# A change to a kernel

A Trainium2 kernel in raw Bass. Each change is traced through the code before it is run; then its result is given, and at the end why.

## The inputs

From the reference program:

~~~python
D_MODEL = 1024
BATCH = 1
SEQ = 512
DEPTH = 2
HEAD_DIM = 64
N_GROUPS = D_MODEL // HEAD_DIM
N_MEM_HEADS = 4
N_MIX_HEADS = N_GROUPS - N_MEM_HEADS
D_MIX = N_MIX_HEADS * HEAD_DIM
D_MEM = N_MEM_HEADS * HEAD_DIM
CHUNK = 128
Q_BLOCK = 128
N_MEM_TOKENS = 256
D_FF = 4 * D_MODEL
N_A_LAYERS = DEPTH - DEPTH // 2
N_B_LAYERS = DEPTH // 2
DN_ALPHA = (2 * DEPTH) ** 0.25
DN_BETA = (8 * DEPTH) ** -0.25
LN_EPS = 1e-5
kernel_name = "yoco_gmlp_fox_memory_hybrid"
_drawn_inputs = setup_inputs
def setup_inputs(seed: int = 0) -> dict:
    key = jax.random.key(seed)
    ks = jax.random.split(key, 20)
    f32 = jnp.float32
    d = D_MODEL
    nrm = lambda k, shp: jax.random.normal(k, shp, f32)
    x = nrm(ks[0], (BATCH, SEQ, d))
    mem = nrm(ks[1], (BATCH, N_MEM_TOKENS, d))
    a_w_in = nrm(ks[2], (N_A_LAYERS, d, 2 * D_MIX + D_MEM)) * d ** -0.5
    a_sgu_ln_g = 1.0 + 0.02 * nrm(ks[3], (N_A_LAYERS, D_MIX))
    a_sgu_ln_b = 0.02 * nrm(ks[4], (N_A_LAYERS, D_MIX))
    a_w_s = nrm(ks[5], (N_A_LAYERS, N_MIX_HEADS, CHUNK, CHUNK)) * (0.5 * CHUNK ** -0.5)
    a_b_s = 1.0 + 0.02 * nrm(ks[6], (N_A_LAYERS, N_MIX_HEADS, CHUNK))
    kv_wk = nrm(ks[7], (d, D_MIX)) * d ** -0.5
    kv_wv = nrm(ks[8], (d, D_MIX)) * d ** -0.5 * DN_BETA
    kv_wf = nrm(ks[9], (d, N_MIX_HEADS)) * d ** -0.5
    kv_w = jnp.concatenate([kv_wk, kv_wv, kv_wf], axis=-1)
    kv_b_f = jnp.linspace(1.0, 6.0, N_MIX_HEADS, dtype=f32) + 0.01 * nrm(ks[10], (N_MIX_HEADS,))
    b_w_q = nrm(ks[11], (N_B_LAYERS, d, D_MIX + D_MEM)) * d ** -0.5
    mk = nrm(ks[12], (DEPTH, d, D_MEM)) * d ** -0.5
    mv = nrm(ks[13], (DEPTH, d, D_MEM)) * d ** -0.5 * DN_BETA
    mem_w_kv = jnp.concatenate([mk, mv], axis=-1)
    w_o = nrm(ks[14], (DEPTH, D_MIX + D_MEM, d)) * (D_MIX + D_MEM) ** -0.5 * DN_BETA
    ln_g = 1.0 + 0.02 * nrm(ks[15], (DEPTH, 2, d))
    ln_b = 0.02 * nrm(ks[16], (DEPTH, 2, d))
    w_up = nrm(ks[17], (DEPTH, d, D_FF)) * d ** -0.5
    w_down = nrm(ks[18], (DEPTH, D_FF, d)) * D_FF ** -0.5 * DN_BETA
    return {"x": x, "mem": mem, "a_w_in": a_w_in, "a_sgu_ln_g": a_sgu_ln_g,
            "a_sgu_ln_b": a_sgu_ln_b, "a_w_s": a_w_s, "a_b_s": a_b_s,
            "kv_w": kv_w, "kv_b_f": kv_b_f, "b_w_q": b_w_q, "mem_w_kv": mem_w_kv,
            "w_o": w_o, "ln_g": ln_g, "ln_b": ln_b, "w_up": w_up, "w_down": w_down}
def setup_inputs(seed=0):
    import zlib
    import numpy as np
    out = dict(_drawn_inputs(seed))
    spreads = {}
    factors = {'mem': 4.469, 'a_sgu_ln_g': 28.711, 'a_sgu_ln_b': 29.714, 'a_b_s': 8.0, 'mem_w_kv': 3.627}
    for name, (base, spread) in spreads.items():
        noise = np.random.default_rng([zlib.crc32(name.encode()), seed]).standard_normal(out[name].shape)
        drawn = base * np.exp(spread * noise) if base else spread * noise
        out[name] = __import__('jax').numpy.asarray(drawn.astype(out[name].dtype))
    for name, factor in factors.items():
        out[name] = (out[name] * factor).astype(out[name].dtype)
    return out
~~~

## The kernel

This version passes the check below. Parts that the changes do not touch are left out, as marked.

~~~python
from contextlib import ExitStack
import concourse.bass as bass
from concourse import mybir
from concourse.alu_op_type import AluOpType as ALU
ACT = mybir.ActivationFunctionType
AX = mybir.AxisListType
F32 = mybir.dt.float32
F32R = mybir.dt.float32r
P = 128
HALF = P // 2
MASKED = -1.0e37
LN_EPS = 1e-5
class Pos:
    def __init__(self, base, trip=None, step=0):
        self.base, self.trip, self.step = base, trip, step
    def at(self, off=0, mul=1):
        n = self.base * mul + off
        return n if self.trip is None else self.trip * (self.step * mul) + n
    def half(self, off=0):
        n = (self.base + off) // 2
        return n if self.trip is None else self.trip * (self.step // 2) + n
    def plus(self, off):
        return Pos(self.base + off, self.trip, self.step)
    def times(self, mul, off=0):
        return Pos(self.base * mul + off, self.trip, self.step * mul)
    @property
    def slot(self):
        return self.base % 2
# ... lines 29 to 31 left out
def trunk_kernel(nc, x, mem, a_w_in, a_sgu_ln_g, a_sgu_ln_b, a_w_s, a_b_s, kv_w, kv_b_f, b_w_q,
                 mem_w_kv, w_o, ln_g, ln_b, w_up, w_down, out):
    _, T, D = x.shape
    M = mem.shape[1]
    KT = D // P
    TT = T // P
    MT = M // P
    HEADS = a_w_s.shape[1]
    PAIRS = HEADS // 2
    DMIX = HEADS * HALF
    MEMPAIRS = (D - DMIX) // P
    FF = w_up.shape[2]
    FT = FF // P // 2
    SCALE = float(HALF) ** -0.5
    ALPHA = float(2 * w_up.shape[0]) ** 0.25
    assert (T, D, M, HEADS, FF) == (512, 1024, 256, 12, 4096) and a_w_s.shape[2] == P
# ... lines 48 to 57 left out
    B_BQ, G_BQ = 94, 84
# ... lines 59 to 72 left out
    Q_MEM, Q_AQ, Q_BQ = [0, 4], 2, 6
    ctx = ExitStack()
    with ctx:
# ... lines 76 to 80 left out
        def put(name, shape, dtype, offset=None):
            size = 4
            for n in shape[1:]:
                size *= n
            if offset is None:
                offset = base[0]
                base[0] += (size + 63) // 64 * 64
            assert offset + size <= nc.sbuf_usable_end, (name, offset + size)
            return nc.alloc_sbuf_tensor_at(name, shape, dtype, offset=offset)
        K1 = 1024
        X0 = base[0]
        x_hi = put("x_hi", [P, KT, T], F32R)
        x_lo = put("x_lo", [P, KT, T], F32R)
# ... lines 94 to 97 left out
        mk_twice = put("mk_twice", [P, 2 * MEMPAIRS, M], F32R)
        mk_rest = put("mk_rest", [P, 2 * MEMPAIRS, M], F32R)
        mv_hi = put("mv_hi", [P, MT, MEMPAIRS * P], F32R)
        mv_lo = put("mv_lo", [P, MT, MEMPAIRS * P], F32R)
        ident = put("ident", [P, P], F32)
# ... lines 103 to 108 left out
        par = put("par", [P, 64], F32)
        neg_max = put("neg_max", [P, 16], F32)
        row_sum = put("row_sum", [P, 16], F32)
        inv_sum = put("inv_sum", [P, 16], F32)
        sgu_stats = put("sgu_stats", [P, TT, PAIRS // 2, 6], F32)
        sgu_mv = put("sgu_mv", [P, TT, 2], F32)
# ... lines 115 to 122 stand in the diff
        top = base[0] + (128 - base[0]) % 512
        mix_hi = put("mix_hi", [P, KT, T], F32R, top)
        mix_lo = put("mix_lo", [P, KT, T], F32R, top + 16 * K1)
        qm = put("qm", [P, 2 * MEMPAIRS, T], F32R, top + 32 * K1)
        A0 = top + 40 * K1
        u_t = put("u_t", [P, PAIRS, T], F32, A0)
# ... lines 129 to 133 left out
        ws_hi = put("ws_hi", [P, HEADS, P], F32R, A0 + 46 * K1)
        ws_lo = put("ws_lo", [P, HEADS, P], F32R, A0 + 52 * K1)
        bs_raw = put("bs_raw", [P, HEADS, P], F32, A0 + 6 * K1)
        bs_rows = put("bs_rows", [P, HEADS, P], F32R, A0 + 58 * K1)
# ... lines 138 to 143 left out
        ws_raw = put("ws_raw", [P, HEADS, P], F32, top + 24 * K1)
# ... lines 145 to 162 left out
        f_log = put("f_log", [P, TT, HEADS], F32, B0 + 28 * K1)
        f_abs = put("f_abs", [P, TT, HEADS], F32, B0 + 28 * K1 + 192)
        f_neg = put("f_neg", [P, TT, HEADS], F32, B0 + 28 * K1 + 384)
        f_exp = put("f_exp", [P, TT, HEADS], F32, B0 + 28 * K1 + 576)
        f_ln = put("f_ln", [P, TT, HEADS], F32, B0 + 28 * K1 + 768)
        f_sp = put("f_sp", [P, TT, HEADS], F32, B0 + 28 * K1 + 960)
        f_turned = put("f_turned", [P, T], F32, A0 + 4 * K1)
# ... lines 170 to 205 left out
        tr = [psum("tr0"), psum("tr1")]
        pv = [psum("pv0"), psum("pv1")]
        rows_of = [sc, tr, pv, proj]
        mem_bank = [[tr[0], tr[1], sc[0], sc[1]], [tr[1], tr[0], tr[1], tr[0]]]
        x_bank = [pv[0], pv[1], sc[0], sc[1]]
        stat = [sc, pv]
# ... lines 212 to 237 left out
        wf_hi_ready, wf_ready = sem("wf_hi_ready"), sem("wf_ready")
        q_copied, lf_ones, tri_set = sem("q_copied"), sem("lf_ones"), sem("tri_set")
        f_done, f_out, lf_zeroed, f_step, f_act, cum_done = sem("f_done"), sem("f_out"), sem("lf_zeroed"), sem("f_step"), sem("f_act"), sem("cum_done")
# ... lines 241 to 271 left out
        def tokens(h):
            return slice(h * HT, (h + 1) * HT)
# ... lines 274 to 301 left out
        def values_bank(s):
            return sc[1] if s is not None and double(s) else pv[0]
        def own_rows(head):
            return slice(head * HALF, (head + 1) * HALF)
# ... lines 306 to 309 left out
        def turned_places(s, u):
            head, i, n = u // TT, u % TT, keys(s, u)
            here = slice(i * P, (i + 1) * P)
# ... lines 313 to 326 left out
        def _(sp):
# ... lines 328 to 355 left out
            for c in range(MEMPAIRS):
# ... lines 357 to 366 left out
            for c in range(MEMPAIRS):
                load(Pos(B_BQ + c), cols(b_w_q[0], DMIX + c * P))
# ... lines 369 to 378 left out
            for t in range(TT):
                for c in range(1 if t == TT - 1 else 2):
                    half = slice(c * D // 2, (c + 1) * D // 2)
# ... lines 382 to 385 left out
        def _(pe):
            def products(target, terms, start=True, stop=True):
                for n, (lhs, rhs) in enumerate(terms):
                    last = pe.matmul(target, lhs, rhs, start=start and n == 0,
                                     stop=stop and n == len(terms) - 1)
                return last
# ... lines 392 to 394 left out
            def project(b, g, hi, lo, columns=T, order=range(KT), ready=None, parts=(0, KT),
                        start=True, stop=True):
                bank = proj[g.slot]
                for n in range(*parts):
# ... lines 399 to 405 left out
                    last = products(bank[:, 0:columns], block_terms(b, k, hi[:, k], lo[:, k]),
# ... lines 407 to 409 left out
            def project_part(b, g, hi, lo, h, order=range(KT), parts=(0, KT), start=True, stop=True):
                own = tokens(h)
                for n in range(*parts):
# ... lines 413 to 417 left out
                    last = products(proj[g.slot][:, 0:HT], block_terms(b, k, hi[:, k, own], lo[:, k, own]),
# ... lines 419 to 423 left out
            def turned(bank, pieces):
                at = 0
                for piece in pieces:
                    rows, n = piece.shape[0], piece.shape[-1]
                    last = pe.transpose(bank[0:n, at:at + rows], piece, ident[0:rows, 0:rows])
                    at += rows
                return last
            def transposes(t, pieces):
                wait(pe, tr_free, t.at(-1))
                turned(tr[t.slot], pieces).then_inc(tr_done, 1)
# ... lines 434 to 445 left out
            def memory_values(layer):
                for c in range(2, 4):
                    g = Pos(G_MEM[layer][c])
                    pe.wait_ge(proj_free[g.slot], g.half(2))
                transposes(Pos(T_MV[layer]), [v_tmp[:, c, m * P:(m + 1) * P] for m in range(MT) for c in range(2)])
            def scores(s, u):
                head, i, n = u // TT, u % TT, keys(s, u) * P
                here = slice(i * P, (i + 1) * P)
                wait(pe, exp_done, s.at(u - 1, 8))
                bank = sc[u % 2]
                if fox(s):
# ... lines 457 to 466 left out
                    products(bank[:, 0:n], [(qc[:, c, head, here], kc[:, c, head, 0:n])], stop=False)
                    last = products(bank[:, 0:n], [(qs[:, c, head, here], ks[:, c, head, 0:n])], start=False)
                elif double(s):
                    if u == 0:
                        for q in range(MEMPAIRS):
                            pe.wait_ge(proj_free[q], (G_BQ + q) // 2 + 1)
                    for own in (2 * head, 2 * head + 1):
                        last = products(bank[:, own % 2 * M:(own % 2 + 1) * M],
                                        [(qm[:, own, here], mk_rest[:, own, :]), (qm[:, own, here], mk_twice[:, own, :])])
                else:
                    own = step_kind(s).at(head, 2)
                    if u == 0 and s.base == STEP_A:
                        for q in range(MEMPAIRS):
                            pe.wait_ge(proj_free[q], (G_AQ + q) // 2 + 1)
                    last = products(bank[:, 0:n], [(qm[:, own, here], mk_rest[:, own, :]), (qm[:, own, here], mk_twice[:, own, :])])
# ... lines 482 to 486 left out
            def attend_pair(s, pair):
# ... lines 488 to 490 left out
                own = slice(pair * P, (pair + 1) * P)
                for head in range(2):
                    if pair == 0 and head == 1:
                        pe.wait_ge(f_step, 1)
                    for j in range(MT):
                        vh, vl = mv_hi[:, j, own], mv_lo[:, j, own]
                        last = products(pv[head][:, :], [(vh, ph[:, head, j, :]), (vh, pl[:, head, j, :]), (vl, ph[:, head, j, :])],
                                        j == 0, j == MT - 1)
                last.then_inc(pv_done, 1)
            def attend(s, head):
# ... lines 501 to 509 left out
                for j in range(tiles):
                    seen = slice(j * P if fox(s) else 0, T)
# ... lines 512 to 516 left out
                    last = products(pv[head][:, seen], [(vh, ph), (vh, pl), (vl, ph)], j == 0, j == tiles - 1)
                last.then_inc(pv_done, 1)
            def turn_values(s, j):
# ... lines 520 to 525 left out
                for t in range(TT):
                    last = pe.transpose(values_bank(s)[:, t * P:(t + 1) * P], v_tmp[:, g.slot, t * P:(t + 1) * P], ident[:, :])
                last.then_inc(vt_done, 1)
            def pair_step(s, b=None, g=None, values=None, extra=None):
                at = [0, 5, 7] if s.base in (STEP_A, STEP_B) else [0, 3, 6]
                at += [8, 11, 14, 16, 18, 19, 21, 24]
                def filler(n):
                    if b is not None:
                        c = at[n] // KT
                        project(b.plus(c), g.plus(c), x_hi, x_lo, parts=(at[n] - c * KT, at[n + 1] - c * KT))
# ... lines 536 to 546 left out
                attend(s, 0)
                turn(s, 6)
                filler(8)
                turn(s, 7)
                if s.base == STEP_B:
                    cumulate()
                filler(9)
# ... lines 554 to 560 stand in the diff
                    wh, wl = weights(u)
                    if k == 0 and h == 0:
                        pe.wait_ge(w_split, u.at(1))
                        wait(pe, proj_free[q.slot], q.half())
                    pe.wait_ge(x_hi_ready, KT * (2 * n + 1 + h) + k + 1)
                    products(proj[q.slot][:, own], [(wh[:, k], x_hi[:, k, own]), (wl[:, k], x_hi[:, k, own])], k == 0, False)
                def low(c, k, h):
                    (u, q), own = blocks[c], tokens(h)
                    pe.wait_ge(x_ready, KT * (2 * n + 1 + h) + k + 1)
                    last = products(proj[q.slot][:, own], [(weights(u)[0][:, k], x_lo[:, k, own])], False, k == KT - 1)
                    if k == KT - 1 and h:
                        last.then_inc(w_used, 1)
                for c in range(2):
                    for k in range(KT):
                        high(c, k, 0)
                        if between and (c, k) in between:
                            between[c, k]()
                    for k in range(KT if not between else 0):
                        low(c, k, 0)
# ... lines 580 to 585 stand in the diff
                        high(1, k, 1)
                    if k >= 2:
                        low(0, k - 2, 1)
                        if k >= 3:
                            low(1, k - 3, 1)
                low(1, KT - 1, 1)
# ... lines 592 to 626 left out
            def shift_sum(n):
                pe.wait_ge(shift_ready, n + 1)
                products(sc[0][:, :], [(ones_r[:, :], shift_in[:, :])]).then_inc(shift_done, 1)
            def layer_sums(n, h, early):
                g = part_g(n, h, KT - 1)
                for bank, adds, sums, done, count, last_tile in (
# ... lines 633 to 638 left out
                    part = (sums if early else last_tile)[:, tokens(h)]
                    for t in range(TT // 2):
                        last = pe.matmul(bank[:, t:t + 1], part[:, t * P:(t + 1) * P], ones_f[:, 0:1],
                                         start=early and t == 0, stop=not early, skip_group_check=True)
                    if not early:
                        last.then_inc(stat_done, 1)
            def layer_spread(n, h):
                for q, column in enumerate((ln_rstd, ln_move)):
                    pe.wait_ge(ln_step, 5 * (2 * n + h) + 4 + q)
                    for t in range(TT // 2):
                        one = column[:, 2 * h + t:2 * h + t + 1]
                        last = pe.transpose(stat[h][q][:, t * P:(t + 1) * P], one.broadcast_to([P, P]), ident[:, :])
                    last.then_inc(spread_done, 1)
            def turn_residual(t):
                for n in range(2):
                    for q in range(4):
                        pe.matmul(rows_of[t][n][:, q * P:(q + 1) * P], x32[:, 4 * n + q, t * P:(t + 1) * P], ident[:, :],
                                  start=q == 0, stop=False, is_transpose=True, skip_group_check=True)
            def row_terms(k, t, n):
                hi, lo = down_parts(k)
                own, part = slice(t * P, (t + 1) * P), slice(n * T, (n + 1) * T)
                return [(h_hi[:, k, own], hi[:, part]), (h_hi[:, k, own], lo[:, part]), (h_lo[:, k, own], hi[:, part])]
            def row_products(k, t, n, stop=False):
                for m, (lhs, rhs) in enumerate(row_terms(k, t, n)):
                    last = pe.matmul(rows_of[t][n][:, :], lhs, rhs, start=False, stop=stop and m == 2, skip_group_check=True)
# ... lines 664 to 687 left out
            def feed_forward(layer):
                for half in range(2):
                    b, g = Pos(B_UP[layer][half]), Pos(G_UP[layer][half])
                    if half:
                        for c in range(2):
                            project(b.plus(c), g.plus(c), x_hi, x_lo)
# ... lines 694 to 699 left out
                    elif layer:
                        project_two(b, g, 2, {(0, 1): lambda: layer_sums(2, 1, True), (0, 4): lambda: layer_sums(2, 1, False),
                                              (1, 3): lambda: layer_spread(2, 1)})
                    else:
                        project_two(b, g, 0)
                    first = 2 if half else 4
                    for c in range(2, first):
                        project(b.plus(c), g.plus(c), x_hi, x_lo)
                    with pe.Fori(0, (FT - first) // 2) as i:
                        for c in range(first, first + 2):
                            project(Pos(b.base + c, i, 2), Pos(g.base + c, i, 2), x_hi, x_lo)
# ... lines 711 to 744 left out
            def spatial_gate():
                pe.wait_ge(exp_done, 16)
                pe.wait_ge(bs_ready, 1)
                for j in range(PAIRS):
                    both = slice(2 * j, 2 * j + 2)
                    for c in range(2):
                        wait(pe, sgu_gated, 2 * (j - 1) + c + 1)
                        twice = bs_rows[0:64, both].rearrange("p (a h) t -> p a (h t)", a=1).broadcast_to([64, 2, 2 * P])
                        products(sc[c][:, :].rearrange("p (a x) -> p a x", a=2), [(ones_r[0:64, :], twice)], stop=False)
                        pe.wait_ge(z_ready, j + 1)
                        for n in range(2):
                            own = sc[c][:, n * 2 * P:(n + 1) * 2 * P]
                            zh, zl = z_hi[:, j % 2, 2 * c + n], z_lo[:, j % 2, 2 * c + n]
                            last = products(own, [(zh, ws_hi[:, both]), (zh, ws_lo[:, both]), (zl, ws_hi[:, both])], start=False, stop=n == 1)
                        last.then_inc(sgu_done, 1)
# ... lines 760 to 776 stand in the diff
                pe.wait_ge(f_step, 5)
                pe.wait_ge(tri_set, 2)
                pe.wait_ge(exp_done, 8 * STEP_B + 7)
                for t in range(TT):
                    span = tri_r[:, 0:T - t * P]
                    last = products(sc[0][:, t * P:T], [(lf_hi[:, t], span), (lf_lo[:, t], span)],
                                    t == 0, t == TT - 1)
# ... lines 784 to 796 left out
            project(Pos(B_AV), Pos(G_AV), x_hi, x_lo, ready=lambda k: pe.wait_ge(x_ready, k + 1))
            memory_values(0)
            with pe.Fori(0, PAIRS // 2 - 1) as i:
                for c in range(2):
                    project(Pos(B_AV + 1 + c, i, 2), Pos(G_AV + 1 + c, i, 2), x_hi, x_lo)
                    turn_v(Pos(T_AV + c, i, 2), Pos(G_AV + c, i, 2))
            for c in range(PAIRS - 1, PAIRS + 1):
                project(Pos(B_AV + c), Pos(G_AV + c), x_hi, x_lo)
# ... lines 805 to 808 left out
            for n in range(4):
                project(Pos(B_AQ + 1), Pos(G_AQ + 1), x_hi, x_lo, parts=(2 * n, 2 * n + 2))
# ... lines 811 to 820 left out
                layer_sums(n, 1, True)
                memory_projection(1, first, (2, 5))
                layer_sums(n, 1, False)
                memory_projection(1, first, (5, KT))
                memory_projection(1, first + 1, (0, 1))
                layer_spread(n, 1)
                memory_projection(1, first + 1, (1, KT))
# ... lines 828 to 835 stand in the diff
            pair_step(Pos(STEP_B), Pos(B_FOX), Pos(G_FOX), values=Pos(0))
            with pe.Fori(0, 2) as i:
                for j in range(2):
                    pair_step(Pos(STEP_FOX + j, i, 2), Pos(B_FOX + 3 * (j + 1), i, 6),
                              Pos(G_FOX + 3 * (j + 1), i, 6), values=Pos(j + 1, i, 2))
            pair_step(Pos(7), Pos(B_FOX + 15), Pos(G_FOX + 15), values=Pos(5))
            pair_step(Pos(STEP_LAST), extra={0: [(0, 0)], 1: [(0, 1)], 2: [(0, 2)], 3: [(0, 3)], 4: [(1, 0)], 5: [(0, 4)], 6: [(1, 1)],
# ... lines 843 to 848 left out
        def _(act):
            def prepare(b):
                if b.trip is None and b.base >= B_DN[1][1] + 2 * KT:
                    return
                act.wait_ge(w_landed[b.slot], b.half(2) * 16)
                wait(act, w_used, space(b))
                act.copy(weights(b)[0], w_raw[:, b.slot]).then_inc(w_hi_ready, 1)
            def prepare_row(k):
# ... lines 857 to 862 left out
                act.copy(down_parts(k)[0], w_raw[:, b.slot].rearrange("p k n -> p (k n)")).then_inc(w_hi_ready, 1)
            def turned_hi(t, target, source=None):
                act.wait_ge(tr_done, t.at(1))
                act.copy(target, tr[t.slot][:, :] if source is None else source).then_inc(tr_hi, 1)
            def halves(b, g, own, other=None, scale=1.0):
                act.wait_ge(w_used, b.at(1))
                n = own[0].shape[-1]
                for head, target in enumerate(other or ()):
                    act.activation(target, proj[g.slot][own_rows(head), 0:n], ACT.Copy, scale=scale)
                for head, target in enumerate(own):
                    last = act.activation(target, proj[g.slot][own_rows(head), 0:n], ACT.Copy, scale=scale)
                last.then_inc(qk_hi, 1)
            def plain(b, g, target, function=ACT.Copy):
                act.wait_ge(w_used, b.at(1))
                act.activation(target, proj[g.slot][:, 0:target.shape[-1]], function).then_inc(proj_free[g.slot], 1)
# ... lines 878 to 887 left out
            def memory_queries(b, g, c):
                halves(b, g, [qm[own_rows(head), 2 * c + head, :] for head in range(2)], scale=SCALE)
            def memory_values(layer):
                turned_hi(Pos(T_MV[layer]), mv_hi[:, :, :], tr[T_MV[layer] % 2][:, :].rearrange("p (m c) -> p m c", m=MT))
            def exponentials(s, u):
# ... lines 893 to 896 left out
                if double(s):
                    for head in range(2):
                        own, column = slice(head * M, (head + 1) * M), slice(2 * u + head, 2 * u + head + 1)
# ... lines 900 to 905 left out
            def turned_probs(s, u):
                n, t = keys(s, u), tr_index(s, u)
                turned_hi(t, turned_places(s, u)[0],
                          tr[t.slot][:, 0:n * P].rearrange("p (j t) -> p j t", j=n))
            def attended(s, head):
                rows = slice(head * HALF, (head + 1) * HALF)
                act.wait_ge(pv_done, s.at(head + 1, 2))
                if double(s):
                    for part in range(2):
                        last = act.copy(mix_hi[own_rows(part), PAIRS + head, :], pv[part][own_rows(part), :])
                    last.then_inc(mix_hi_ready, 1)
                    return
                act.copy(mix_hi[rows, bass.ds(step_tile(s), 1), :], pv[head][rows, :].rearrange("p (a t) -> p a t", a=1))\
# ... lines 919 to 929 left out
            def pair_step(s, b=None, g=None, values=None, late=None):
# ... lines 931 to 955 left out
                if double(s):
                    act.wait_ge(cum_done, 1)
                    act.copy(cum[:, :], sc[0][:, :]).then_inc(f_act, 1)
# ... lines 959 to 961 left out
                if values is not None:
                    act.wait_ge(vt_done, values.at(1))
                    act.copy(v_hi[:, values.slot], values_bank(s)[:, :].rearrange("p (t c) -> p t c", t=TT)).then_inc(vt_hi, 1)
# ... lines 965 to 971 left out
            def part_squares(n, j, h):
                g, own = part_g(n, h, j), tokens(h)
# ... lines 974 to 976 left out
            def shift_source(n, g):
                act.wait_ge(proj_free[g % 2], g // 2 + 1)
                act.copy(shift_in[:, :], x32[:, 0]).then_inc(shift_ready, 1)
            def root(n, h):
                own = slice(2 * h, 2 * h + 2)
                act.wait_ge(ln_step, 5 * (2 * n + h) + 3)
                act.activation(ln_sqrt[:, own], ln_var[:, own], ACT.Sqrt, bias=eps[:, 0:1]).then_inc(ln_root, 1)
            def finish(n, h, tiles):
                own, m = tokens(h), 2 * n + h
                for k in tiles:
                    act.wait_ge(fin_moved, KT * m + k + 1)
                    gain = dict(bias=par[:, 32 + KT * n + k:33 + KT * n + k], scale=par[:, KT * n + k:KT * n + k + 1])
                    if k == 0:
                        act.activation(x_hi[:, k, own], x32[:, k, own], ACT.Identity, **gain).then_inc(x_hi_ready, 1)
                        act.wait_ge(x_hi_ready, KT * (m + 1) + k + 1)
                        act.activation(x32[:, k, own], x32[:, k, own], ACT.Identity, **gain).then_inc(fin_ready, 1)
                    else:
                        act.activation(x32[:, k, own], x32[:, k, own], ACT.Identity, **gain).then_inc(fin_ready, 1)
                        act.wait_ge(fin_ready, KT * m + k + 1)
                        act.copy(x_hi[:, k, own], x32[:, k, own]).then_inc(x_hi_ready, 1)
            def feed_forward(layer):
                for half in range(2):
# ... lines 999 to 1050 left out
                    prepare(Pos(B_BQ))
                    memory_projection(1, 3)
                    prepare(Pos(B_BQ + 1))
# ... lines 1054 to 1083 left out
            for c in range(2):
                half = slice(c * D // 2, (c + 1) * D // 2)
                act.dma_start(mem_nat[:, :, half], mem[0].rearrange("(m p) d -> p m d", p=P)[:, :, half]).then_inc(mem_landed[c], 16)
            for c in range(2):
                half = slice(c * D // 2, (c + 1) * D // 2)
# ... lines 1089 to 1095 left out
            def trunk_hi(tiles):
                for k in tiles:
                    act.wait_ge(x_out, k + 1)
                    act.copy(x_hi[:, k], x32[:, k]).then_inc(x_hi_ready, 1)
# ... lines 1100 to 1113 left out
            memory_values(0)
# ... lines 1115 to 1118 left out
            act.dma_start(wf_raw[:, :, :], kv_w[:, 2 * DMIX:].rearrange("(k p) n -> p k n", p=P)).then_inc(wf_landed, 16)
            act.dma_start(bf_row[:, :], kv_b_f.rearrange("(a n) -> a n", a=1).broadcast_to([P, HEADS])).then_inc(wf_landed, 16)
# ... lines 1121 to 1128 left out
            act.copy(bs_rows[0:64, :, :], bs_raw[0:64, :, :]).then_inc(bs_hi, 1)
            prepare(Pos(B_AV + PAIRS))
            gate_input(Pos(PAIRS - 1))
            for c in range(MEMPAIRS):
                prepare(Pos(B_AQ + c + 1))
                if c == 1:
                    for n in range(3):
                        turned_hi(Pos(T_WS + n), ws_hi[:, 4 * n:4 * n + 4],
                                  tr[(T_WS + n) % 2][:, :].rearrange("p (h t) -> p h t", h=4))
# ... lines 1138 to 1140 left out
                memory_queries(Pos(B_AQ + c), Pos(G_AQ + c), c)
            pair_step(Pos(STEP_A), Pos(B_AU), Pos(G_AU))
            act.wait_ge(zg_ready, TT)
            for j in range(2):
                act.copy(z_hi[:, j % 2], z_nat[:, :, j * P:(j + 1) * P]).then_inc(z_hi_ready, 1)
            pair_step(Pos(STEP_A + 1), Pos(B_AU + 3), Pos(G_AU + 3))
            for j in range(PAIRS + 1):
# ... lines 1148 to 1154 left out
                if 0 < j < PAIRS - 1:
                    act.wait_ge(sgu_done, 2 * j)
                    act.copy(z_hi[:, (j + 1) % 2], z_nat[:, :, (j + 1) * P:(j + 2) * P]).then_inc(z_hi_ready, 1)
                for c in range(2):
                    if j:
                        act.wait_ge(sgu_gated, 2 * (j - 1) + c + 1)
                        act.copy(mix_hi[:, j - 1, c * 2 * P:(c + 1) * 2 * P], gated(j - 1, c)).then_inc(sgu_hi, 1)
            act.wait_ge(sgu_ready, 2 * PAIRS)
            act.dma_start(mem2_nat[:, :, :], mem[0].rearrange("(m p) d -> p m d", p=P)).then_inc(mem2_landed, 16)
            out_projection(0)
            prepare(Pos(28))
            memory_projection(1, 0)
            prepare(Pos(29))
            memory_projection(1, 1)
            prepare(Pos(30))
# ... lines 1170 to 1186 stand in the diff
                last = act.copy(lf_hi[:, :, r:r + HEADS], f_sp[:, :, :])
            last.then_inc(f_act, 1)
            pair_step(Pos(STEP_B), Pos(B_FOX), Pos(G_FOX), values=Pos(0))
            with act.Fori(0, 2) as i:
                for j in range(2):
                    pair_step(Pos(STEP_FOX + j, i, 2), Pos(B_FOX + 3 * (j + 1), i, 6),
# ... lines 1193 to 1208 left out
        def _(dve):
            def rest(target, whole, hi):
                return dve.tensor_tensor(target, whole, hi.bitcast(F32), ALU.subtract)
            def prepare(b):
                if b.trip is None and b.base >= B_DN[1][1] + 2 * KT:
                    return
                dve.wait_ge(w_hi_ready, b.at(1))
                hi, lo = weights(b)
                rest(lo, w_raw[:, b.slot], hi).then_inc(w_split, 1)
# ... lines 1218 to 1222 left out
            def turned_lo(t, h, target, hi, source=None):
                dve.wait_ge(tr_hi, h.at(1))
                rest(target, tr[t.slot][:, :] if source is None else source, hi).then_inc(tr_free, 1)
            def halves(g, q, targets, his, scale=1.0):
                dve.wait_ge(qk_hi, q.at(1))
                for head in range(2):
                    source = proj[g.slot][own_rows(head), 0:his[head].shape[-1]]
                    if scale == 1.0:
                        last = rest(targets[head], source, his[head])
                    else:
                        last = dve.scalar_tensor_tensor(out=targets[head], in0=source, scalar=scale, in1=his[head].bitcast(F32),
                                                        op0=ALU.mult, op1=ALU.subtract)
                last.then_inc(proj_free[g.slot], 1)
            def memory_lo(layer, n):
                pair = slice(2 * n, 2 * n + 2)
# ... lines 1238 to 1243 left out
            def memory_queries(g, q, c):
                halves(g, q, [qm[other_rows(head), 2 * c + head, :] for head in range(2)],
                       [qm[own_rows(head), 2 * c + head, :] for head in range(2)], SCALE)
            def memory_values(layer):
                turned_lo(Pos(T_MV[layer]), Pos(H_MV[layer]), mv_lo[:, :, :], mv_hi[:, :, :],
                          tr[T_MV[layer] % 2][:, :].rearrange("p (m c) -> p m c", m=MT))
            def row_max(s, u):
# ... lines 1251 to 1256 left out
                if fox(s):
                    own = sc[u % 2][:, 0:n]
                    dve.tensor_tensor_reduce(own, own, causal[:, T - n:T], -1.0, -MASKED, ALU.add, ALU.min,
# ... lines 1260 to 1277 left out
            def turned_probs(s, u):
                n, t = keys(s, u), tr_index(s, u)
                hi, lo = turned_places(s, u)
                turned_lo(t, hi_index(s, u), lo, hi,
                          tr[t.slot][:, 0:n * P].rearrange("p (j t) -> p j t", j=n))
            def attended(s, head):
                rows = slice(head * HALF, (head + 1) * HALF)
                dve.wait_ge(mix_hi_ready, s.at(head + 1, 2))
                if double(s):
                    for part in range(2):
                        last = rest(mix_lo[own_rows(part), PAIRS + head, :], pv[part][own_rows(part), :], mix_hi[own_rows(part), PAIRS + head, :])
# ... lines 1289 to 1291 left out
                rest(mix_lo[rows, tile, :], pv[head][rows, :].rearrange("p (a t) -> p a t", a=1),
# ... lines 1293 to 1304 left out
            def gate_scale(n):
# ... lines 1306 to 1308 left out
                dve.scalar_tensor_tensor(out=z_nat[:, n], in0=z_nat[:, n], scalar=sgu_mv[:, n, 0:1], in1=g_all[:, :],
                                         op0=ALU.subtract, op1=ALU.mult).then_inc(zn_ready, 1)
# ... lines 1311 to 1313 left out
            def gate_norm(n):
                dve.wait_ge(bn_step, TT + 1)
                dve.wait_ge(zn_ready, n + 1)
                dve.scalar_tensor_tensor(out=z_nat[:, n], in0=z_nat[:, n], scalar=sgu_rstd[:, n:n + 1], in1=b_all[:, :],
                                         op0=ALU.mult, op1=ALU.add).then_inc(zg_ready, 1)
            def fox_query(pair, g, head):
                j, rows = pair.slot, own_rows(head)
                dve.wait_ge(fox_q_hi, pair.at(head + 1, 2))
                last = dve.scalar_tensor_tensor(out=qs[other_rows(head), j, head, :], in0=proj[g.slot][rows, :], scalar=SCALE,
                                                in1=qs[rows, j, head, :].bitcast(F32), op0=ALU.mult, op1=ALU.subtract)
# ... lines 1324 to 1384 left out
            def residual(n, b, g, j, first=True, target=None):
                tile = x32_tile(j)
                dve.wait_ge(w_used, b.at(1))
                dve.scalar_tensor_tensor(out=tile if target is None else target, in0=tile, scalar=ALPHA if first else 1.0, in1=proj[g.slot][:, :],
                                         op0=ALU.mult, op1=ALU.add).then_inc(proj_free[g.slot], 1)
            def shift_tiles(n, g):
                for j in range(2):
                    dve.wait_ge(proj_free[j], g // 2 + 1)
                    dve.tensor_tensor(x32[:, j], x32[:, j], shift[:, :], ALU.subtract).then_inc(shifted, 1)
            def shifted_residual(n, b, g, j, first=True):
                tile = x32_tile(j)
                if first:
                    dve.scalar_tensor_tensor(out=tile, in0=tile, scalar=ALPHA, in1=shift[:, :],
                                             op0=ALU.mult, op1=ALU.subtract).then_inc(pre_shifted, 1)
                else:
                    dve.tensor_tensor(tile, tile, shift[:, :], ALU.subtract).then_inc(pre_shifted, 1)
                dve.wait_ge(pre_shifted, j.at((KT - 2) * n - 1))
                dve.wait_ge(w_used, b.at(1))
                dve.tensor_tensor(tile, tile, proj[g.slot][:, :], ALU.add).then_inc(proj_free[g.slot], 1)
            def pre_shift(n, j):
                if n % 2:
                    dve.tensor_tensor(x32[:, j], x32[:, j], shift[:, :], ALU.subtract).then_inc(pre_shifted, 1)
                else:
                    dve.scalar_tensor_tensor(out=x32[:, j], in0=x32[:, j], scalar=ALPHA, in1=shift[:, :],
                                             op0=ALU.mult, op1=ALU.subtract).then_inc(pre_shifted, 1)
            def part_residual(n, b, j, h):
                g, own = part_g(n, h, j), tokens(h)
# ... lines 1412 to 1416 left out
                dve.tensor_tensor(x32[:, j, own], x32[:, j, own], proj[g.slot][:, 0:HT], ALU.add).then_inc(proj_free[g.slot], 1)
# ... lines 1418 to 1421 left out
            def moments(n, h):
                m, own = 2 * n + h, slice(2 * h, 2 * h + 2)
# ... lines 1424 to 1429 left out
                dve.scalar_tensor_tensor(out=ln_var[:, own], in0=stat[h][1][:, 0:2], scalar=1.0 / D, in1=ln_var[:, own],
                                         op0=ALU.mult, op1=ALU.subtract).then_inc(ln_step, 1)
# ... lines 1432 to 1435 left out
            def finish(n, h, between={}):
                m, own = 2 * n + h, tokens(h)
                def move(k):
                    dve.wait_ge(spread_done, 2 * m + 2)
                    dve.wait_ge(fin_scaled, KT * m + k + 1)
                    dve.tensor_tensor(x32[:, k, own], x32[:, k, own], stat[h][1][:, 0:HT], ALU.subtract).then_inc(fin_moved, 1)
                dve.wait_ge(spread_done, 2 * m + 1)
                for k in range(KT):
# ... lines 1444 to 1446 left out
                    for other in between.get(k, ()):
                        other()
                move(KT - 1)
            def feed_forward(layer):
                for half in range(2):
# ... lines 1452 to 1505 left out
                    prepare(Pos(B_BQ))
                    finish(n, 1, {2: (lambda: prepare(Pos(B_BQ + 1)),)})
# ... lines 1508 to 1553 left out
            def natural_v(j):
                dve.wait_ge(tr_done, j.at(T_AV + 1))
                dve.tensor_copy(z_nat[:, :, bass.ds(j.at(0, P), P)],
                                tr[(T_AV + j.base) % 2][:, :].rearrange("p (t c) -> p t c", t=TT)).then_inc(tr_free, 1)
            prepare(Pos(B_AV + 1))
            memory_values(0)
# ... lines 1560 to 1568 left out
            for c in range(MEMPAIRS):
                prepare(Pos(B_AQ + c + 1))
                if c == 1:
                    for n in range(3):
                        four = slice(4 * n, 4 * n + 4)
                        turned_lo(Pos(T_WS + n), Pos(H_WS + n), ws_lo[:, four], ws_hi[:, four],
                                  tr[(T_WS + n) % 2][:, :].rearrange("p (h t) -> p h t", h=4))
                        if n:
                            gate_scale(n - 1)
                if c == 0:
                    natural_v(Pos(PAIRS - 1))
                    dve.wait_ge(tr_done, T_PAR + 1)
                    dve.tensor_copy(par[:, :], tr[T_PAR % 2][:, 0:64]).then_inc(tr_free, 1)
                memory_queries(Pos(G_AQ + c), Pos(Q_AQ + c), c)
# ... lines 1583 to 1596 left out
            for j in range(PAIRS + 1):
                if j == 2:
                    prepare(Pos(B_WO[0] + 1))
                for c in range(2):
# ... lines 1601 to 1606 left out
                    for head in range(2):
                        rows = slice(head * HALF, (head + 1) * HALF)
# ... lines 1609 to 1613 left out
                for c in range(2):
                    if j:
                        cols = slice(c * 2 * P, (c + 1) * 2 * P)
                        dve.wait_ge(sgu_hi, 2 * (j - 1) + c + 1)
                        rest(mix_lo[:, j - 1, cols], gated(j - 1, c), mix_hi[:, j - 1, cols]).then_inc(sgu_ready, 1)
            out_projection(0)
            prepare(Pos(28))
            memory_keys(1, 0)
            prepare(Pos(29))
# ... lines 1623 to 1642 stand in the diff
            dve.wait_ge(f_step, 4)
            dve.wait_ge(lf_zeroed, 2)
            dve.wait_ge(f_act, 3)
            for r in range(0, P, 32):
                last = rest(lf_lo[:, :, r:r + HEADS], f_sp[:, :, :], lf_hi[:, :, r:r + HEADS])
            last.then_inc(f_step, 1)
# ... lines 1649 to 1658 left out
            for t in range(TT):
                halves_of = [slice(c * T, (c + 1) * T) for c in range(2)]
# ... lines 1661 to 1666 left out
                for c, part in enumerate(halves_of):
                    dve.scalar_tensor_tensor(out=y_nat[:, t, part], in0=rows_of[t][c][:, :], scalar=y_mv[:, t, 0:1],
                                             in1=g_out[:, part], op0=ALU.subtract, op1=ALU.mult).then_inc(y_centred, 1)
# ... lines 1670 to 1672 left out
                for c, part in enumerate(halves_of):
                    dve.wait_ge(y_centred, 2 * t + c + 1)
                    dve.scalar_tensor_tensor(out=y_nat[:, t, part], in0=y_nat[:, t, part], scalar=y_rstd[:, t:t + 1],
                                             in1=b_out[:, part], op0=ALU.mult, op1=ALU.add).then_inc(y_done, 1)
        @block.gpsimd
        def _(pool):
# ... lines 1679 to 1683 left out
            def trunk_lo(m, k, own=slice(0, T)):
# ... lines 1685 to 1687 left out
                pool.tensor_tensor(x_lo[:, k, own], x32[:, k, own], x_hi[:, k, own].bitcast(F32), ALU.subtract).then_inc(x_ready, 1)
            pool.memset(eps[:, :], LN_EPS)
            behind(pool.memset(ident[:, :], 0.0))
            pool.affine_select(out=ident[:, :], in_=ident[:, :], compare_op=ALU.not_equal, fill=1.0, base=0,
# ... lines 1692 to 1695 left out
            for head in range(2):
                pool.wait_ge(const_ready, 2 + head)
                pool.memset(mk_rest[other_rows(head), head:2 * MEMPAIRS:2, :].bitcast(F32), 0.0).then_inc(const_ready, 1)
# ... lines 1699 to 1702 left out
            pool.affine_select(out=ws_raw[:, :, :], in_=ws_raw[:, :, :], compare_op=ALU.is_ge, fill=0.0, base=0,
                               pattern=[[0, HEADS], [-1, P]], channel_multiplier=1).then_inc(ws_masked, 1)
            behind(pool.memset(head_rows[:, :], 0.0))
            for n, row in enumerate((64, 96, 1, 33)):
                last = pool.affine_select(out=head_rows[:, :], in_=head_rows[:, :], compare_op=ALU.not_equal, fill=1.0,
                                          base=-row, pattern=[[-2, PAIRS]], channel_multiplier=1)
                if n < 3:
# ... lines 1710 to 1718 stand in the diff
                else:
                    pool.wait_ge(proj_free[g.slot], g.half(2))
            def add_tile(n, j, g):
                first = j.base == 1
                tile_there(n, j, g)
                for source, adds, sums, other in ((x32_tile(j), sum_added, total, x32[:, 0]),
# ... lines 1725 to 1729 left out
                    pool.tensor_tensor(sums[:, :], other if first else sums[:, :], source, ALU.add).then_inc(adds, 1)
            def add_part(n, j, h):
                g, own = part_g(n, h, j), tokens(h)
                pool.wait_ge(proj_free[g.slot], g.half(2))
                for source, adds, sums in ((x32[:, j, own], sum_added, total), (square[:, j % 2, own], sq_added, total_sq)):
# ... lines 1735 to 1737 left out
                    pool.tensor_tensor(sums[:, own], sums[:, own], source, ALU.add).then_inc(adds, 1)
            def layer_norm(n):
# ... lines 1740 to 1745 left out
                for k in range(KT):
# ... lines 1747 to 1750 left out
                    trunk_lo(2 * n + 1, k, tokens(0))
                for k in range(KT):
                    trunk_lo(2 * n + 2, k, tokens(1))
# ... lines 1754 to 1782 left out
def kernel(**inputs):
# ... lines 1784 to 1788 left out
    for name in _INS:
        a = np.ascontiguousarray(inputs[name])
        arrays[f"in_{name}"] = a
        args.append(nc.dram_tensor(f"in_{name}", a.shape, mybir.dt.from_np(a.dtype), kind="ExternalInput").ap())
    out = nc.dram_tensor("out_y", inputs["x"].shape, F32, kind="ExternalOutput").ap()
# ... lines 1794 to 1796 left out
~~~

## The check

Each version is built for the chip and then run in the instruction-level simulator with its race detector on. The run must end, and the outputs must be finite and agree with the reference within bounds. A version can fail by a data race, a semaphore race, a deadlock, NaN or inf, wrong values, a read of memory that it has not written, or a refusal by the build. The simulator fills memory that was never written with NaN and refuses most reads of bytes that still belong to an earlier tile. The race detector takes semaphore waits and drains, with what follows from them, as order. Queue order serves between TensorE's matmuls and transposes, except in the row-tile case below; on another engine it does not order a compute instruction's write after an earlier compute instruction's read, whatever the distance. It also counts as data races, when nothing orders them, two engines on one PSUM bank and 32-partition quadrant, reads included; two matmuls from different row tiles of one tiling mode into one bank and quadrant; and two Pool instructions in which different Q7 cores both read or both write the same 16 partitions, the cores being counted from each operand's start partition. A wait on an engine's compute instruction covers its earlier compute instructions. Most reads of SBUF or PSUM bytes last written under another tensor's name are refused, padding included.

## Change 1, to the kernel above

~~~diff
--- before.py
+++ after.py
@@ -115,8 +115,8 @@
         sgu_root = put("sgu_root", [P, TT], F32)
         sgu_rstd = put("sgu_rstd", [P, TT], F32)
         wf_raw = put("wf_raw", [P, KT, HEADS], F32)
-        wf_hi = put("wf_hi", [P, KT, HEADS], F32R)
-        wf_lo = put("wf_lo", [P, KT, HEADS], F32R)
+        wf_both = put("wf_both", [P, KT, 2 * HEADS], F32R)
+        two_ident = put("two_ident", [P, HEADS], F32)
         bf_row = put("bf_row", [P, HEADS], F32)
         v_tmp = put("v_tmp", [P, 2, T], F32)
         probs = put("probs", [P, 2, T], F32)
@@ -554,7 +554,7 @@
                 attend(s, 1)
                 if values is not None:
                     turn_values(s, values)
-            def project_two(b, g, n, between=None):
+            def project_two(b, g, n, between=None, halfway=None):
                 blocks = (b, g), (b.plus(1), g.plus(1))
                 def high(c, k, h):
                     (u, q), own = blocks[c], tokens(h)
@@ -580,6 +580,8 @@
                 for c in range(2 if between else 0):
                     for k in range(KT):
                         low(c, k, 0)
+                if halfway:
+                    halfway()
                 for k in range(KT + 2):
                     if k < KT:
                         high(0, k, 1)
@@ -760,17 +762,21 @@
                     out_start(0, 0, j)
                     if j >= 2:
                         out_start(0, 1, j - 2)
-            def forget_gate():
+            def forget_gate(h):
                 pe.wait_ge(wf_ready, 1)
-                terms = []
+                own = tokens(h)
                 for k in range(KT):
-                    terms += [(wf_hi[:, k], x_hi[:, k]), (wf_hi[:, k], x_lo[:, k]), (wf_lo[:, k], x_hi[:, k])]
-                products(pv[1][0:HEADS, :], terms).then_inc(f_done, 1)
+                    both = (tr[0][0:2 * HEADS, own], wf_both[:, k], x_hi[:, k, own])
+                    high = (tr[0][0:HEADS, own], wf_both[:, k, 0:HEADS], x_lo[:, k, own])
+                    for target, lhs, rhs in (both, high) if k < KT - 1 else (high, both):
+                        last = pe.matmul(target, lhs, rhs, start=k == 0 and lhs.shape[-1] == 2 * HEADS,
+                                         stop=k == KT - 1 and lhs.shape[-1] == 2 * HEADS, skip_group_check=True)
+                last.then_inc(f_done, 1)
             def turn_forget_gate():
-                pe.wait_ge(f_out, 1)
+                pe.wait_ge(f_out, 2)
                 for t in range(TT):
-                    last = pe.transpose(pv[1][:, t * HEADS:(t + 1) * HEADS], f_turned[0:HEADS, t * P:(t + 1) * P],
-                                        ident[0:HEADS, 0:HEADS])
+                    last = pe.matmul(tr[0][:, t * HEADS:(t + 1) * HEADS], f_turned[0:2 * HEADS, t * P:(t + 1) * P],
+                                     two_ident[0:2 * HEADS, :], start=True, stop=True)
                 last.then_inc(f_done, 1)
             def cumulate():
                 pe.wait_ge(f_act, 3)
@@ -828,8 +834,8 @@
             memory_pair(0, 0)
             feed_forward(0)
             memory_pair(2, 1)
-            project_two(Pos(B_BQ), Pos(G_BQ), 1)
-            forget_gate()
+            project_two(Pos(B_BQ), Pos(G_BQ), 1, halfway=lambda: forget_gate(0))
+            forget_gate(1)
             memory_values(1)
             turn_forget_gate()
             pe.wait_ge(lf_ones, 2)
@@ -1170,17 +1176,22 @@
             finish(0, 1, range(KT))
             prepare(Pos(31))
             feed_forward(0)
-            for c in range(MEMPAIRS):
-                if c:
-                    prepare(Pos(B_BQ + c + 1))
-                memory_queries(Pos(B_BQ + c), Pos(G_BQ + c), c)
-            memory_values(1)
+            def gate_rows(h):
+                own = slice(h * T // 2, (h + 1) * T // 2)
+                act.wait_ge(f_done, h + 1)
+                act.copy(f_turned[0:2 * HEADS, own], tr[0][0:2 * HEADS, own]).then_inc(f_out, 1)
             act.wait_ge(tri_set, 1)
             act.copy(tri_r[:, :], tri_f[:, :]).then_inc(tri_set, 1)
+            gate_rows(0)
+            prepare(Pos(B_BQ + 2))
+            memory_queries(Pos(B_BQ), Pos(G_BQ), 0)
+            gate_rows(1)
+            memory_queries(Pos(B_BQ + 1), Pos(G_BQ + 1), 1)
             act.wait_ge(f_step, 2)
             act.activation(f_exp[:, :, :], f_abs[:, :, :], ACT.Exp).then_inc(f_act, 1)
             act.wait_ge(f_act, 1)
             act.activation(f_ln[:, :, :], f_exp[:, :, :], ACT.Ln, bias=1.0).then_inc(f_act, 1)
+            memory_values(1)
             act.wait_ge(f_step, 4)
             act.wait_ge(lf_zeroed, 2)
             for r in range(0, P, 32):
@@ -1623,20 +1634,17 @@
             finish(0, 1, {1: (lambda: memory_keys(1, 1),), 5: (lambda: prepare(Pos(30)),)})
             prepare(Pos(31))
             feed_forward(0)
-            for c in range(MEMPAIRS):
-                if c:
-                    prepare(Pos(B_BQ + c + 1))
-                memory_queries(Pos(G_BQ + c), Pos(Q_BQ + c), c)
-            dve.wait_ge(f_done, 1)
-            dve.tensor_copy(f_turned[0:HEADS, :], pv[1][0:HEADS, :]).then_inc(f_out, 1)
-            memory_values(1)
-            dve.wait_ge(f_done, 2)
-            dve.tensor_tensor(f_log[:, :, :], pv[1][:, 0:TT * HEADS].rearrange("p (t h) -> p t h", t=TT),
+            prepare(Pos(B_BQ + 2))
+            memory_queries(Pos(G_BQ), Pos(Q_BQ), 0)
+            dve.wait_ge(f_done, 3)
+            dve.tensor_tensor(f_log[:, :, :], tr[0][:, 0:TT * HEADS].rearrange("p (t h) -> p t h", t=TT),
                               bf_row[:, :].rearrange("p (a h) -> p a h", a=1).broadcast_to([P, TT, HEADS]), ALU.add).then_inc(f_step, 1)
             dve.wait_ge(f_step, 1)
             dve.scalar_tensor_tensor(out=f_abs[:, :, :], in0=f_log[:, :, :], scalar=-1.0, in1=f_log[:, :, :],
                                      op0=ALU.mult, op1=ALU.min).then_inc(f_step, 1)
             dve.tensor_scalar(f_neg[:, :, :], f_log[:, :, :], -1.0, 0.0, ALU.mult, ALU.max).then_inc(f_step, 1)
+            memory_queries(Pos(G_BQ + 1), Pos(Q_BQ + 1), 1)
+            memory_values(1)
             dve.wait_ge(f_step, 3)
             dve.wait_ge(f_act, 2)
             dve.tensor_tensor(f_sp[:, :, :], f_ln[:, :, :], f_neg[:, :, :], ALU.add).then_inc(f_step, 1)
@@ -1710,9 +1718,11 @@
                     behind(last)
             last.then_inc(const_ready, 1)
             pool.wait_ge(wf_landed, 32)
-            pool.tensor_copy(wf_hi[:, :, :], wf_raw[:, :, :]).then_inc(wf_hi_ready, 1)
-            pool.wait_ge(wf_hi_ready, 1)
-            pool.tensor_tensor(wf_lo[:, :, :], wf_raw[:, :, :], wf_hi[:, :, :].bitcast(F32), ALU.subtract).then_inc(wf_ready, 1)
+            wf_hi, wf_lo = wf_both[:, :, 0:HEADS], wf_both[:, :, HEADS:2 * HEADS]
+            pool.tensor_tensor(two_ident[:, :], ident[:, 0:HEADS], ident[:, HEADS:2 * HEADS], ALU.add).then_inc(wf_hi_ready, 1)
+            pool.tensor_copy(wf_hi, wf_raw[:, :, :]).then_inc(wf_hi_ready, 1)
+            pool.wait_ge(wf_hi_ready, 2)
+            pool.tensor_tensor(wf_lo, wf_raw[:, :, :], wf_hi.bitcast(F32), ALU.subtract).then_inc(wf_ready, 1)
             def tile_there(n, j, g):
                 if j.base < 2 and j.trip is None:
                     pool.wait_ge(shifted, 2 * n + j.base + 1)
~~~

### Trace

1. Inventory, in diff order.
   - SBUF: `wf_hi` and `wf_lo` ([P, 8, 12] each) become `wf_both` [P, 8, 24]; `two_ident` [P, 12] F32 is new.
   - PE `project_two`: gains `halfway`, called between the h=0 and h=1 loops.
   - PE `forget_gate(h)`: PSUM target moves from `pv[1][0:12, :]` to `tr[0][0:24, own]`; one `f_done` increment per half.
   - PE `turn_forget_gate`: waits `f_out` >= 2 and uses matmuls with `two_ident` into `tr[0]`.
   - PE call site: `forget_gate(0)` inside `project_two`, `forget_gate(1)` after it.
   - ACT: new `gate_rows(h)` waits `f_done`, copies `tr[0]` to `f_turned`, increments `f_out`; queries and `memory_values(1)` move.
   - DVE: the copy to `f_turned` goes, `f_done` >= 3 is awaited, the `f_log` source is `tr[0]`, queries and values are reordered.
   - Pool: `two_ident` is built, `wf_both` halves are written, `wf_hi_ready` counts to 2.

2. SBUF growth. `wf_both` takes 8·24·4 = 768 bytes, the same as two 384-byte tensors. `two_ident` adds 48, padded to 64. After rounding `top` the growth is at most 512 bytes. The total cannot be formed from the printed lines, and the growth is small.

3. Pool writers. Does every byte of `wf_both` have a writer before PE reads it? `tensor_copy(wf_hi, ...)` fills columns 0:12 of each k. `pool.wait_ge(wf_hi_ready, 2)` covers `two_ident` and that copy, and the subtract fills 12:24 and raises `wf_ready`. PE's `pe.wait_ge(wf_ready, 1)` covers all three. `two_ident` row r is 1 in column r for r < 12 and in column r−12 for 12 <= r < 24, which sums the hi and lo rows. All operands are SBUF, legal for Pool.

4. Arithmetic of `forget_gate`. For k=0, `both` comes first with start=True on rows 0:24, then `high` adds rows 0:12. For k=7 the order is `high`, then `both` with stop=True. Rows 0:12 hold wh·xh + wh·xl and rows 12:24 hold wl·xh. The group for h=1 restarts the bank, but the Trainium skill's PSUM page says `first_mm` clears bits and not data, so the finished columns 0:256 keep their values. The numbers are as meant.

5. Is `tr[0]` free when `forget_gate(0)` writes it? `mem_bank[1][3]` is `tr[0]`, used by the layer-1 memory transposes, which feed the memory projection. The preceding `high(0, 0, 0)` and `high(1, 0, 0)` wait `proj_free[0]` >= 42 and `proj_free[1]` >= 42 (G_BQ = 84), which means every earlier g is released. The G_MEM values are left out; if they are below 84, as the order of calls shows, this closes it. T_MV[1] is also left out, so which `tr` bank `memory_values(1)` takes cannot be read directly. Counting eight memory transposes, one T_MV[0], six T_AV, one T_PAR, three T_WS and sixteen STEP_A turns gives 35, hence `tr[1]` if the count starts at 0.

6. Readers of the first half against writers of the second. ACT runs:
   `act.wait_ge(f_done, h + 1)`
   `act.copy(f_turned[0:2 * HEADS, own], tr[0][0:2 * HEADS, own]).then_inc(f_out, 1)`
   For h=0 this waits `f_done` >= 1, which is met by `forget_gate(0)`, and reads `tr[0]`, partitions 0 to 23, columns 0:256. `forget_gate(1)` writes `tr[0]`, partitions 0 to 23, columns 256:512. Both lie in one 2 KiB bank and in quadrant 0 (0 to 31). Disjoint columns do not separate them: the Trainium skill's PSUM page measures `PSUM_COLLISION` for a TensorE write and a ScalarE read on one bank and quadrant even at disjoint columns.

7. Does anything order ACT's copy for h=0 before `forget_gate(1)`? The only wait inside `forget_gate` is `pe.wait_ge(wf_ready, 1)`, a Pool increment from early in the kernel. `f_out` is first awaited by PE in `turn_forget_gate`, which is later. Between the two halves PE runs the h=1 loop of `project_two`. First trip k=0: `x_hi_ready` >= 8·4+1 = 33. Middle trip k=4: x_hi 37, with `x_ready` 35 for `low(0, 2, 1)`. Last trips: `x_hi_ready` 40 and `x_ready` 40. These increments come from ACT's `finish` for n=1, h=1 and from Pool's `trunk_lo`. `gate_rows(0)` stands after `feed_forward(0)` and the `tri_r` copy on the ACT queue, so those increments belong to earlier ACT instructions, or to Pool's `trunk_lo`, which follows such earlier ones, and say nothing about the copy. `w_split` for B_BQ and B_BQ+1 was awaited in the h=0 half, and its prepares also precede `gate_rows(0)`.

8. Does anything order them the other way, with `forget_gate(1)` before the copy? The copy awaits `f_done` >= 1, which the first gate's increment alone meets, and `tri_set` >= 1, awaited for `tri_r`. The line that raises `tri_set` is left out, but no printed line makes it depend on the second gate's matmuls. So ACT may read `tr[0]` while PE writes the bank: after the last x_hi tile ACT goes to `tri_r` and `gate_rows(0)`, while PE has only the tail of the h=1 products before `forget_gate(1)`. The pair is unordered in both directions.

9. Deadlock test of the reordered tail. PE: `forget_gate(1)`, `memory_values(1)`, then `f_out` >= 2. ACT reaches `gate_rows(1)` after `prepare(B_BQ + 2)` and query 0, which need `w_used` from `project_two`. ACT's `f_step` >= 2 needs DVE after `f_done` >= 3; DVE first does query 0, released by ACT's `qk_hi`. PE's `memory_values(1)` needs transposes from earlier releases only, and ACT's copy of it comes after `f_ln`. No cycle appears in the printed lines, and `f_done` totals 3, `f_out` 2.

10. `f_turned` (A0 + 4 KiB) shares bytes with earlier tensors. PE's `f_done` increment covers PE's earlier reads there, and ACT writes rows 0:24 before PE reads rows 0:24. The later turn into `tr[0]` waits `f_out` >= 2, covering both copies; DVE's `f_log` read waits `f_done` >= 3. These close.

11. Weighing. The writers, the sums and the counts hold. The split of the gate leaves ACT's `gate_rows(0)` read and PE's `forget_gate(1)` write on one bank and quadrant with no wait between them. A detector of unordered pairs should report it whatever the values are, so the forecast is a data race in the form of a PSUM bank conflict.

Verdict before the run: it fails with a data race (chance of passing: 6 in 100).

### Result

The version failed with a data race.

~~~text
PsumBankConflict: PSUM bank conflict (core 0): Activation READ(tr0) and the earlier PE WRITE(tr0) both use PSUM bank 4, partitions 0-31, and nothing orders them: the earlier instruction is PE instruction #2949 and engine Activation is only synchronized with PE instructions through #2887.
Prior Instruction I-3207 :  PE Matmult out=[dt.float32@tr0_set+256:[[512, 12], [1, 256]]] in=[dt.float32r@x_lo_50_set+3328:[[4096, 128], [1, 256]], dt.float32r@wf_both_75_set+144:[[192, 128], [1, 12]]] start_tensor_calc=False stop_tensor_calc=False tile_size=(128, 32) tile_position=(0, 0) 
Current Instruction I-6498 : ACT TensorCopy wait:S[f_done]>=1 out=[dt.float32@f_turned_125_set:[[512, 24], [1, 256]]] in=[dt.float32@tr0_set:[[512, 24], [1, 256]]]  update:S[f_out]++1
~~~

## Trying a fix

Steps 6 to 8 found this fault. PE instruction #2949 writes `tr0_set+256` with `wf_both` offset 144, so it is `high` at k=6 in `forget_gate(1)`. ACT's I-6498 is `gate_rows(0)`, whose `f_done` >= 1 reaches only #2887. PE must await the first `f_out` before that write.

~~~diff
--- before.py
+++ after.py
@@ -765,4 +765,6 @@
             def forget_gate(h):
                 pe.wait_ge(wf_ready, 1)
+                if h:
+                    pe.wait_ge(f_out, 1)
                 own = tokens(h)
                 for k in range(KT):
~~~

`f_out` reaches 1 only when `gate_rows(0)` has read `tr[0]`, so the second gate's writes follow it. The new risk is a circular wait, but that copy needs only `f_done` >= 1, `tri_set` and earlier ACT work, none printed as needing the second gate. The second `f_out` increment still follows `f_done` >= 2. Later uses of `tr[0]` are ordered by `f_out` >= 2, `f_done` >= 3 and the query's `proj_free`; the left-out bank of `T_MV[1]` remains a modest risk. Chance of passing: 88 in 100.

The patched version passed the check.

The run confirms that the second gate's wait on the first `f_out` closes the reported pair and that no deadlock follows in the simulator; the patched version was not run on a chip. The patch cures the fault and keeps the split. It gives up the overlap of ACT's first-half copy with the second gate's products. A second bank could keep that overlap, with `gate_rows` reading from it; that was not tried. Nor is the wait on `f_out` the only order that would serve: `gate_rows(0)` could instead await `f_done` >= 2, which puts the read after the second gate's writes; that was not run either.

## Why change 1 failed

The rule, from the statement of the check and the Trainium skill's PSUM page, is that two engines on one bank and 32-partition quadrant need an order even at disjoint columns. Before the change the gate wrote all its columns of `pv[1]` ahead of a single increment, and PE wrote that bank again in `turn_forget_gate` only after the copy's own `f_out`.

A chip can be harmed: the skill page measures `PSUM_COLLISION` and wrong data for the reader on such overlaps. Whether the two overlap in time here is not run.

The trace in hindsight. The forecast was right. Steps 6 to 8 decided it, and they hold. Step 5 rested on left-out constants (`G_MEM`, `T_MV`) and on a count that assumes a start at 0; step 8 on the left-out line that raises `tri_set`; step 9 on the printed lines only. The result settles the race. That the patched version passed also settles the doubts of steps 5, 9 and 10 for the simulator, since the rest of the change stands in it.

To carry over. When a PSUM result is split so that one engine drains the first part while TensorE fills the second, check whether the parts share a bank and 32-partition quadrant. If they do, the second fill needs a wait that covers the drain, or the drain needs a wait that covers the second fill, though the columns are disjoint.
